# A change to a kernel

A Trainium2 kernel in Tile. Each change is traced through the code before it is run; then its result is given, and at the end why.

## The inputs

From the reference program:

~~~python
D_MODEL = 1024
BATCH = 1
SEQ = 1024
DEPTH = 2
GRID_W = 64
CTX_LEN = 256
EPS = 1e-6
FOURIER_GROUPS = 4
FOURIER_DIM = D_MODEL // 2
FOURIER_GROUP_DIM = FOURIER_DIM // FOURIER_GROUPS
SSD_D_INNER = D_MODEL
SSD_HEAD_DIM = 64
SSD_HEADS = SSD_D_INNER // SSD_HEAD_DIM
SSD_GROUPS = 2
SSD_STATE = 128
SSD_GN = SSD_GROUPS * SSD_STATE
SSD_CONV = 5
SSD_CONV_DIM = SSD_D_INNER + 2 * SSD_GN
SSD_CHUNK = 128
EVEN_IN = FOURIER_DIM + SSD_D_INNER + SSD_CONV_DIM + 2 * SSD_HEADS
EVEN_MIX = FOURIER_DIM + SSD_D_INNER
SGU_DIM = D_MODEL
SGU_GROUPS = 4
SGU_GROUP_DIM = SGU_DIM // SGU_GROUPS
CHUNK_ROWS = 2
SGU_CHUNK = CHUNK_ROWS * GRID_W
POOL_WINDOWS = (2, 4, 8, 16)
POOL_GROUPS = len(POOL_WINDOWS)
POOL_DIM = D_MODEL // 2
POOL_GROUP_DIM = POOL_DIM // POOL_GROUPS
ODD_IN = 2 * SGU_DIM + POOL_DIM
ODD_MIX = SGU_DIM + POOL_DIM
D_FF = 4 * D_MODEL
N_EVEN = (DEPTH + 1) // 2
N_ODD = DEPTH // 2
kernel_name = 'hybrid_fourier_ssd_sgu_pool_dit'
~~~

The reference program's inputs, by name, type and shape:

~~~text
x: float32 [1, 1024, 1024]
c: float32 [1, 1024]
ctx: float32 [1, 256, 1024]
c_ctx: float32 [1024]
ada_w: float32 [2, 1024, 6144]
ada_b: float32 [2, 6144]
mix_norm_g: float32 [2, 1024]
ffn_norm_g: float32 [2, 1024]
ffn_w1: float32 [2, 1024, 4096]
ffn_w2: float32 [2, 4096, 1024]
ev_w_in: float32 [1, 1024, 3104]
ev_conv_w: float32 [1, 5, 1536]
ev_conv_b: float32 [1, 1536]
ev_dt_bias: float32 [1, 2, 16]
ev_a_log: float32 [1, 2, 16]
ev_d_skip: float32 [1, 16]
ev_ssd_norm_g: float32 [1, 1024]
ev_w_out: float32 [1, 1536, 1024]
od_w_in: float32 [1, 1024, 2560]
od_sgu_ln_g: float32 [1, 1024]
od_sgu_ln_b: float32 [1, 1024]
od_w_s: float32 [1, 4, 128, 128]
od_b_s: float32 [1, 4, 128]
od_pool_w: float32 [1, 4, 128, 128]
od_pool_scale: float32 [1, 512]
od_w_out: float32 [1, 1536, 1024]
final_g: float32 [1024]
~~~

## The kernel

This version passes the check below. Parts that the changes do not touch are left out, as marked.

~~~python
from contextlib import ExitStack
import numpy as np
import concourse.bass as bass
import concourse.tile as tile
from concourse import mybir
from concourse._compat import with_exitstack
F32 = mybir.dt.float32
F32R = mybir.dt.float32r
AF = mybir.ActivationFunctionType
ALU = mybir.AluOpType
PSUM = bass.MemoryType.PSUM
DRAM = bass.MemoryType.DRAM
P = 128
D = 1024
L = 1024
LC = 256
KT = D // P
EPS = 1e-6
HALF = 512
DFF = 4096
NH = 16
HP = 64
F_DIM = 512
Z0 = F_DIM
X0 = Z0 + D
# ... lines 26 to 28 left out
NCH = L // P
# ... lines 30 to 32 left out
def _row_layout():
    at = 0
    for name, n in (
        ("mix_g", 16), ("ffn_g", 16), ("ada_b", 96),
        ("conv_w", 60), ("conv_b", 12), ("ln_g", 8), ("ln_b", 8), ("pool_scale", 4),
        ("final_g", 8), ("ssd_g", 8),
    ):
        ROWS[name] = at
        at += n
    return at
N_ROWS = _row_layout()
def constants():
    i = np.arange(P)
    ident = np.eye(P)
    up = (i[:, None] <= i[None, :]).astype(np.float64)
    lo = (i[:, None] >= i[None, :]).astype(np.float64)
    ups = (i[:, None] < i[None, :]).astype(np.float64)
    los = (i[:, None] > i[None, :]).astype(np.float64)
    ones = np.ones((P, P))
    cmat = np.concatenate([ident, up, lo, ups, los, ones], 1)
    ang = 2 * np.pi * ((i[:, None] * i[None, :]) % P) / P
    sc = 1.0 / np.sqrt(P * L)
    cdft = np.concatenate([np.cos(ang) * sc, np.sin(ang) * sc], 1)
    n = np.arange(L // 4)
    ke = np.arange(0, 516, 2)
    ko = np.arange(1, 512, 2)
    ae = 2 * np.pi * ((n[:, None] * ke[None, :]) % L) / L
    ao = 2 * np.pi * ((n[:, None] * ko[None, :]) % L) / L
# ... lines 61 to 73 stand in the diff
    def fetch(self, n):
        while len(self.got) < min(n, len(self.loads)):
            self.got.append(self.loads[len(self.got)]())
    def take(self):
        self.fetch(self.at + self.depth + 1)
        w, self.got[self.at] = self.got[self.at], None
        self.at += 1
        return w
class ConvIn:
    def __init__(self, trunk, w, extra):
        self.trunk, self.w = trunk, w
        pool, bufs = (extra, 1) if extra else (trunk.xrp, 3)
        t = self.t = pool.tile([P, L + 4], F32, tag="xr", name="xr", bufs=bufs)
        trunk.nc.vector.memset(t[:, 0:2], 0.0)
        trunk.nc.vector.memset(t[:, L + 2:L + 4], 0.0)
    def half(self, hf, h):
        ps = self.trunk.gemm_tile(self.w, 0, h, HALF)
        self.trunk.nc.scalar.copy(self.t[:, 2 + hf * HALF:2 + (hf + 1) * HALF], ps)
class Norm:
# ... lines 93 to 95 left out
    def add(self, src):
# ... lines 97 to 109 left out
        pt = t.ps()
# ... lines 111 to 116 left out
    def scale(self):
# ... lines 118 to 122 left out
        self.steps = self._split()
    def _split(self):
        t = self.trunk
        n = self.ss.shape[-1]
        tmp = lambda: t.tp.tile([P, HALF], F32, tag="nt", name="nt", bufs=3)
# ... lines 128 to 130 left out
    def split(self, n=KT):
        for _ in range(n):
            next(self.steps, None)
# ... lines 134 to 148 left out
class IntoOut:
# ... lines 150 to 155 left out
        self.norm, self.todo = Norm(trunk, None, None, None), []
# ... lines 157 to 162 left out
    def store(self, o, t0, q):
        t = self.trunk
        t.nc.sync.dma_start(t.out[0, t0:t0 + P, q * HALF:(q + 1) * HALF], o)
# ... lines 166 to 205 left out
class Trunk:
    def __init__(self, ctx, tc, a, out):
        self.ctx, self.tc, self.nc, self.a, self.out = ctx, tc, tc.nc, a, out
    def pool(self, name, bufs=1, side=None, space=None, stack=None):
        kw = {"space": space} if space is not None else {}
        if side is not None:
            kw["side"] = side
        if space is None:
            kw["reuse_waits"] = "tile"
        return (stack or self.ctx).enter_context(self.tc.tile_pool(name=name, bufs=bufs, **kw))
    def ps(self):
        t = self.pm.tile([P, 512], F32, tag="m", name="psm")
        return t
    def pgemm(self):
        t = self.pg.tile([P, 512], F32, tag="g", name="psg")
        return t
    def mm(self, out, lhsT, rhs, start=True, stop=True):
        self.nc.tensor.matmul(out, lhsT=lhsT, rhs=rhs, start=start, stop=stop)
    def mm3(self, out, lh, ll, rh, rl, start, stop):
        self.mm(out, lh, rh, start, False)
        self.mm(out, lh, rl, False, False)
        self.mm(out, ll, rh, False, stop)
    def transpose(self, out, in_, ident=None):
        self.nc.tensor.transpose(out, in_, self.ident if ident is None else ident)
    def split(self, hi, lo, x):
        self.nc.scalar.copy(hi, x)
        self.nc.vector.tensor_tensor(lo, x, hi.bitcast(F32), ALU.subtract)
    def wload(self, src, kt, cols, pool=None):
        raw = self.wp.tile([P, kt, cols], F32, tag="wraw", name="wraw", bufs=2)
        self.nc.sync.dma_start(raw, src)
        pool = pool or self.wp
        hi = pool.tile([P, kt, cols], F32R, tag="whi", name="whi")
        lo = pool.tile([P, kt, cols], F32R, tag="wlo", name="wlo")
        self.split(hi, lo, raw)
        return [(hi[:, k, :], lo[:, k, :]) for k in range(kt)]
    def wcols(self, w, c0, pool=None):
        r = []
        for k0 in range(0, w.shape[0], D):
            k1 = min(k0 + D, w.shape[0])
            r += self.wload(w[k0:k1, c0:c0 + P].rearrange("(k p) c -> p k c", p=P), (k1 - k0) // P, P, pool)
        return r
    def wrow(self, w, r0):
        return self.wload(w[r0:r0 + P, :].rearrange("(k p) c -> p k c", p=P), 1, w.shape[1])
    def setup(self):
        nc, a = self.nc, self.a
        self.cp = self.pool("consts")
        self.dp = self.pool("dram", space=DRAM)
        cp = self.cp
        cmat = cp.tile([P, 6 * P], F32, name="cmat")
        nc.sync.dma_start(cmat, a["cmat"])
        s = lambda n: cmat[:, n * P:(n + 1) * P]
        self.ident, self.up, self.lo, self.ups, self.los, self.ones = (s(n) for n in range(6))
# ... lines 258 to 264 left out
        self.cols = cp.tile([P, 2, P], F32, name="cols")
        self.silu = cp.tile([P, KT, 2], F32, name="silu")
# ... lines 267 to 281 left out
        pt = self.ps()
        self.transpose(pt[:, :16], crow, self.ident[:16, :16])
        nc.scalar.activation(self.silu, pt[:, :16].rearrange("p (j t) -> p t j", j=2), AF.Silu)
    def load_rows(self, sp):
        nc, a = self.nc, self.a
        rows = sp.tile([P, 2, P], F32, name="rows")
# ... lines 288 to 306 left out
    def ada_first(self, s, sp, hook=None):
# ... lines 308 to 317 left out
    def ada_first_finish(self, s, acc, sp):
        nc = self.nc
        for n in range(2):
# ... lines 321 to 327 left out
            bias = self.colv("ada_b", s * KT + 4 * n, 4)
# ... lines 329 to 333 left out
    def ada_sums(self, layer, part, sp, rows=1):
        for _ in self.ada_steps(layer, part, sp, acc := sp.tile([P, D], F32, tag="aacc", name="aacc", bufs=2), rows):
            pass
        return acc
    def ada_steps(self, layer, part, sp, acc, rows, tag="araw", bufs=None):
        nc = self.nc
        w = self.a["ada_w"][layer]
        cols = D // 2 * rows
# ... lines 342 to 352 left out
    def ada_finish(self, layer, part, sp, acc):
        nc = self.nc
        pt = self.ps()
# ... lines 356 to 359 left out
        if part in (1, 4):
            name, slot = ("mix_g", 2 * layer) if part == 1 else ("ffn_g", 2 * layer + 1)
# ... lines 362 to 371 left out
    def scaled(self, srcs, n, r, amul, tmps):
        for k in range(KT):
            t = tmps()[:, :n]
            self.nc.vector.scalar_tensor_tensor(t, srcs[k], amul[:, k:k + 1], r, ALU.mult, ALU.mult)
            yield t
    def shifted(self, ts, shift, alloc):
        outs = []
        for k, t in enumerate(ts):
            hi, lo = alloc(), alloc()
            self.nc.scalar.activation(hi, t, AF.Identity, bias=shift[:, k:k + 1])
            self.nc.vector.scalar_tensor_tensor(lo, t, shift[:, k:k + 1], hi.bitcast(F32), ALU.add, ALU.subtract)
            outs.append((hi, lo))
        return outs
    def modulate(self, srcs, n, r, amul, shift, tmps, alloc):
        return self.shifted(self.scaled(srcs, n, r, amul, tmps), shift, alloc)
    def gemm_tile(self, w, c, rhs, n, order=None):
        ps = self.pgemm()
        last = len(rhs) - 1
        s = slice(c * P, (c + 1) * P)
        for i, k in enumerate(order or range(len(rhs))):
            self.mm3(ps[:, :n], w[k][0][:, s], w[k][1][:, s], *rhs[k], i == 0, i == last)
        return ps[:, :n]
    def layer0_mixer(self):
        nc, a = self.nc, self.a
        dp = self.dp
        self.lat_d = dp.tile([D, L], F32, name="lat_d")
# ... lines 398 to 472 stand in the diff
            hp0 = self.pool("h0", bufs=16, stack=hs)
            xp = self.pool("start", bufs=1, side="right", stack=xs)
            tmp = lambda: xp.tile([P, 512], F32, tag="mt", name="mt", bufs=2)
            def tokens(src, t0, n):
                nt = n // P
                ss = xp.tile([P, 8], F32, tag="ss", name="ss", bufs=3)
                xts = []
                for c in range(nt):
                    xt = xp.tile([P, D], F32, tag="xin", name="xin", bufs=4)
                    nc.sync.dma_start(xt, src[t0 + c * P:t0 + (c + 1) * P, :])
                    for q in range(2):
                        junk = xp.tile([P, 512], F32, tag="junk", name="junk")
                        nc.scalar.activation(junk, xt[:, q * 512:(q + 1) * 512], AF.Square,
                                             accum_out=ss[:, q * 4 + c:q * 4 + c + 1])
                    xts.append(xt)
                ts = []
                for k in range(KT):
# ... lines 490 to 492 left out
                    t = xp.tile([P, HALF], F32, tag="xt", name="xt", bufs=12)
                    (nc.vector.tensor_copy if k % 2 else nc.scalar.copy)(t[:, :n], pt[:, :n])
                    ts.append(t[:, :n])
# ... lines 496 to 502 left out
            def store(ts, hf):
                for k in range(KT):
                    nc.sync.dma_start(self.lat_d[k * P:(k + 1) * P, hf * HALF:(hf + 1) * HALF], ts[k])
            with ExitStack() as st:
                sp = self.pool("adaf", bufs=1, stack=st)
# ... lines 508 to 514 left out
                pre = []
# ... lines 516 to 525 left out
            pool = self.pool("h1", bufs=16, stack=hs)
            hcp = self.pool("hc", bufs=16, stack=hcs)
            self.xrp = self.pool("xr", bufs=3, stack=body)
            cin = [self.conv_in(None if i < 3 else wx) for i in range(4)]
            for c in cin[:3]:
                c.half(0, h[0])
            x1, r1 = tokens(a["x"][0], HALF, HALF)
            cin[3].half(0, h[0])
            store(x0, 0)
            h.append(self.modulate(x1, HALF, self.spread(r1, HALF, tmp()), self.amul[:, 0, :], self.ada[:, 0, :], tmp,
                                   halloc(HALF)))
            for c in cin[:2]:
                c.half(1, h[1])
            pool = hcp
            xc, rc = tokens(a["ctx"][0], 0, LC)
            store(x1, 1)
            hc = self.modulate(xc, LC, self.spread(rc, LC, tmp()), self.amul[:, 4, :], self.adac[:, 0, :], tmp, halloc(LC))
            for c in cin[2:]:
                c.half(1, h[1])
        return h, hc, self.pool("conv", bufs=2, stack=body), cin
    def halves(self, half):
        w = []
        def run(hf):
            if not w:
# ... lines 550 to 561 stand in the diff
            self.nc.scalar.copy(ft, self.gemm_tile(w, 0, h[hf], HALF))
            self.nc.scalar.dma_start(self.f_d[ct * P:(ct + 1) * P, hf * HALF:(hf + 1) * HALF], ft)
        return self.halves(half)
    def l0_params(self, sm):
        nc, a = self.nc, self.a
# ... lines 567 to 572 stand in the diff
        pt = self.ps()
        for c in range(nt):
            self.transpose(pt[:, c * P:(c + 1) * P], src[:, c * P:(c + 1) * P])
        t = sp.tile([P, nt * P], F32, tag="tok", name="tok", bufs=3)
        nc.scalar.copy(t, pt[:, :nt * P])
        nc.scalar.dma_start(dst.rearrange("(c t) d -> t c d", t=P), t.rearrange("t (c d) -> t c d", d=P))
    def conv_in(self, extra=None):
        return ConvIn(self, self.ws.take(), extra)
    def conv_out(self, ct, cin, hc, ap, cv):
        nc = self.nc
        parts = [(self.conv(ct, cin.t, L, ap, "cacc"), 0, L)]
        if ct < 10:
            t = cv.tile([P, LC + 4], F32, tag="xc", name="xc")
            nc.vector.memset(t[:, 0:2], 0.0)
            nc.vector.memset(t[:, LC + 2:LC + 4], 0.0)
            nc.scalar.copy(t[:, 2:2 + LC], self.gemm_tile(cin.w, 0, hc, LC))
            parts.append((self.conv(ct, t, LC, cv, "cctx"), L, LC))
        if ct >= 8:
            nc.gpsimd.dma_start(self.bc_d[ct - 8], parts[0][0])
        def tokens():
            for acc, t0, n in parts if ct < 10 else []:
                for s in range(0, n, 512):
                    m = min(512, n - s)
# ... lines 596 to 607 stand in the diff
        acc = pool.tile([P, n], F32, tag=tag, name=tag, bufs=2 if n == L else 1)
        nc.scalar.activation(acc, xr[:, 0:n], AF.Copy, scale=cw(0))
        for k in range(1, 5):
            nc.vector.scalar_tensor_tensor(acc, xr[:, k:k + n], cw(k), acc, ALU.mult, ALU.add)
        nc.scalar.activation(acc, acc, AF.Silu, bias=self.col("conv_b", ct))
        return acc
    def dt_path(self, w_in, h, hc, cv, sp, sm):
        nc = self.nc
        nchunk = NCH + NCC
        raw = sp.tile([P, KT, 32], F32, name="dtraw", bufs=1)
        nc.scalar.dma_start(raw, w_in[:, DT0:DT0 + 32].rearrange("(k p) c -> p k c", p=P))
        wdt = sp.tile([P, KT, P], F32R, name="wdt", bufs=1)
        nc.vector.memset(wdt.bitcast(F32)[:, :, 64:128], 0.0)
        nc.scalar.copy(wdt[:, :, 0:32], raw)
        nc.vector.tensor_tensor(wdt[:, :, 32:64], raw, wdt[:, :, 0:32].bitcast(F32), ALU.subtract)
        t64 = cv.tile([P, nchunk, 64], F32, tag="cacc", name="t64")
        at = 0
        for rhs, m in ((h[0], HALF), (h[1], HALF), (hc, LC)):
            ps = self.pgemm()
            for k in range(KT):
                for j in range(2):
                    self.mm(ps[:, :m], wdt[:, k, :], rhs[k][j], k == 0 and j == 0, k == KT - 1 and j == 1)
            dtT = cv.tile([64, HALF], F32, tag="tok", name="dtT", bufs=3)
            nc.scalar.copy(dtT[:, :m], ps[:64, :m])
# ... lines 632 to 637 left out
        mk = lambda name, tag=None, pool=sm: pool.tile([P, nchunk, 32], F32, name=name, tag=tag or name, bufs=1)
        tm = lambda name, tag: mk(name, name, sp)
        v = tm("dv", "cr0")
        bcast = lambda t: t.unsqueeze(1).to_broadcast([P, nchunk, 32])
        nc.vector.tensor_tensor(v, t64[:, :, 0:32], t64[:, :, 32:64], ALU.add)
        nc.vector.tensor_tensor(v, v, bcast(self.dtbias), ALU.add)
        s2, p = tm("ds2", "cr1"), tm("dp", "mm")
        ex = [sp.tile([P, nchunk + 1, 32], F32, name=n, bufs=1) for n in ("dex0", "dex1")]
        nc.scalar.dma_start(ex[0][:, nchunk, :], self.a["ev_a_log"][0].rearrange("d h -> (d h)").partition_broadcast(P))
        s, e = ex[0][:, :nchunk, :], ex[1][:, :nchunk, :]
        nc.vector.tensor_scalar(s, v, -1.0, None, ALU.mult)
        nc.vector.tensor_tensor(s, s, v, ALU.min)
        nc.scalar.activation(ex[1], ex[0], AF.Exp)
        nc.vector.tensor_scalar(s, e, 2.0, None, ALU.add)
        nc.vector.reciprocal(s, s)
        nc.vector.tensor_tensor(s, s, e, ALU.mult)
        nc.vector.tensor_tensor(s2, s, s, ALU.mult)
        nc.vector.tensor_scalar(p, s2, 1.0 / 15.0, None, ALU.mult)
        for m in (13, 11, 9, 7, 5, 3):
            nc.vector.scalar_tensor_tensor(p, p, 1.0 / m, s2, ALU.add, ALU.mult)
        nc.vector.scalar_tensor_tensor(p, p, 1.0, s, ALU.add, ALU.mult)
        nc.vector.tensor_scalar(v, v, 0.0, None, ALU.max)
        self.dt = mk("dt")
        nc.vector.scalar_tensor_tensor(self.dt, p, 2.0, v, ALU.mult, ALU.add)
# ... lines 662 to 672 stand in the diff
                if ex:
# ... lines 674 to 689 stand in the diff
        v3 = lambda t: t.rearrange("p (h q) -> p h q", q=HP)
        def load(c):
            xt = sb.tile([P, 512], F32, tag="xt", name="xt", bufs=3)
            nc.sync.dma_start(xt, self.xb_d[c * P:(c + 1) * P, g * 512:(g + 1) * 512])
# ... lines 694 to 702 stand in the diff
        def step(prev, ps, c, d):
            dst = sb.tile([P, 512], F32, tag="hf", name="hf", bufs=3)
            if prev is None:
                nc.vector.tensor_copy(dst, ps)
            else:
# ... lines 708 to 793 stand in the diff
            nc.scalar.activation(zt, y1, AF.Square, accum_out=ss)
            nc.gpsimd.tensor_scalar(ss, ss, 1.0 / 512, EPS, ALU.mult, ALU.add)
# ... lines 796 to 820 stand in the diff
        nc.sync.dma_start(cd, a["cdft"])
        sd = fp.tile([P, 2, 1028], F32, name="sd", bufs=1)
        nc.sync.dma_start(sd, a["sdft"].rearrange("(n p) k -> p n k", p=P))
        fe = fp.tile([P, 516], F32, name="fe", bufs=1)
        fo = fp.tile([P, 516], F32, name="fo", bufs=1)
# ... lines 826 to 832 stand in the diff
            fold = fp.tile([P, 4, 256], F32, name="fold")
            for q, (t, op) in enumerate(((fe, ALU.add), (fe, ALU.subtract), (fo, ALU.subtract), (fo, ALU.add))):
                nc.vector.tensor_tensor(fold[:, q, :], t[:, :256], t[:, 512:256:-1], op)
            nc.vector.tensor_copy(fold[:, 3, 0:1], fo[:, 256:257])
            pt = self.ps()
            self.mm(pt[:, 0:1], cd[:, :P], fe[:, 256:257])
            mid = fp.tile([P, 2], F32, tag="mid", name="mid")
            nc.vector.tensor_copy(mid[:, 0:1], pt[:, 0:1])
            nc.vector.tensor_scalar(mid[:, 1:2], mid[:, 0:1], -1.0, None, ALU.mult)
            st = []
            for b in range(2):
                pt = self.ps()
                for q in range(4):
                    self.mm(pt[:, q * P:(q + 1) * P], fold[:, q, b * P:(b + 1) * P], cd[:, (q % 2) * P:(q % 2 + 1) * P])
                t = fp.tile([P, 4, P], F32, tag="fst", name="fst", bufs=2)
                nc.scalar.copy(t, pt.rearrange("p (q k) -> p q k", k=P))
                st.append(t)
            return st, mid, fp.tile([P, L], F32, tag="fy", name="fy")
        def second(g, odd, st, mid, y):
            for q, off, w, n in (((2, 516, 256, 256),) if odd else ((0, 0, 258, 257),)):
                pa, pb = self.ps(), self.ps()
                for r, ps in enumerate((pa, pb)):
# ... lines 855 to 868 left out
        got = {}
# ... lines 870 to 877 left out
    def out_proj(self, layer, y, extra):
        nc = self.nc
        lat = [[None] * 2 for _ in range(KT)]
        order = [(ct, hf) for hf in range(2) for ct in (0, 1)]
# ... lines 882 to 887 left out
        for ct, hf in order:
# ... lines 889 to 908 left out
    def load_y(self, tiles, y, alloc, gain=None, halves=(0, 1)):
        nc = self.nc
        for hf in halves:
            for k in tiles:
                t = self.ytmp()
                nc.sync.dma_start(t, self.y_d[k * P:(k + 1) * P, hf * HALF:(hf + 1) * HALF])
                hi, lo = alloc(), alloc()
# ... lines 916 to 922 left out
    def ffn(self, layer, lat, norms, extra, after):
# ... lines 924 to 927 left out
        def up(cs):
# ... lines 929 to 931 left out
            order = [(q, hf) for q in range(len(tiles)) for hf in range(2)]
            if len(cs) > 1:
                order = [(q, hf) for hf in range(2) for q in range(len(tiles))]
            for i, (q, hf) in enumerate(order):
# ... lines 936 to 945 left out
                hi, lo = self.alloc_r(), self.alloc_r()
# ... lines 947 to 951 left out
        def down(rs):
            wt = [self.ws.take()[0] for _ in range(2 * len(rs))]
            order = [(ct, hf, slice(0, HALF)) for ct in range(KT) for hf in range(2)]
            if len(rs) > 1:
                order = [(ct, hf, sl) for hf, sl in after.blocks for ct in range(KT)]
# ... lines 957 to 976 left out
    def layer1_mixer(self, norms, close_lat):
# ... lines 978 to 990 left out
        def v_gemm(cb, hf, hook=None):
# ... lines 992 to 1008 left out
        with ExitStack() as st:
# ... lines 1010 to 1026 left out
            edge = vp.tile([P, 4, 2, 8], F32, name="edge")
# ... lines 1028 to 1052 left out
            for g in range(4):
                wt = self.ws.take()
                r = POOL_R[g]
                W = L + 2 * r
                pp = vp.tile([P, L + 16], F32, tag="pp", name="pp")
# ... lines 1058 to 1110 left out
        self.pg = self.pool("pg", bufs=ng, space=PSUM, stack=stack)
        self.pm = self.pool("pm", bufs=8 - ng, space=PSUM, stack=stack)
    def run(self):
        self.setup()
        a = self.a
        with ExitStack() as st:
            self.psum(2, st)
            base, y = self.layer0_mixer()
        self.actB = self.pool("actB", bufs=16)
        base.close()
        self.psum(4, self.ctx)
        self.wp = self.pool("w", bufs=5, side="right")
        self.ws = Stream(self.weight_order())
        lstack = ExitStack()
        def open_lat():
            self.lp = self.pool("lat", bufs=16, side="right", stack=lstack)
            tp = self.tp = self.pool("tmp", bufs=2, side="right", stack=lstack)
            self.ytmp = lambda: tp.tile([P, HALF], F32, tag="nt", name="yraw", bufs=3)
        open_lat()
        self.load_y(range(8, 12), y, self.alloc_r, "ssd_g")
        lat, norms = self.out_proj(0, y, [(0, 3), (0, 4), (0, 5)])
        nxt = self.norms(2, 6)
        self.ffn(0, lat, norms, [(1, part) for part in range(6)], IntoNorm(self, nxt))
        y = self.layer1_mixer(nxt, lstack.close)
        open_lat()
        self.load_y(range(8), y, self.alloc_h)
        lat, norms = self.out_proj(1, y, [])
        self.ffn(1, lat, norms, [], IntoOut(self))
        lstack.close()
    def weight_order(self):
        a = self.a
        cols = lambda w, c0: (lambda: self.wcols(w, c0))
# ... lines 1143 to 1181 left out
~~~

## The check

Each version is built for the chip and then run in the instruction-level simulator with its race detector on. The run must end, and the outputs must be finite and agree with the reference within bounds. A version can fail by a data race, a semaphore race, a deadlock, NaN or inf, wrong values, a read of memory that it has not written, or a refusal by the build. The simulator fills memory that was never written with NaN and refuses most reads of bytes that still belong to an earlier tile. Tile gives a tile its slot at its first write; tiles of one tag take their slots in the order in which the code first writes them, while other ready work may be reordered; a deadlock over slots is found when the kernel is built.

## Change 1, to the kernel above

~~~diff
--- before.py
+++ after.py
@@ -61,13 +61,18 @@
     so = np.sin(ao)
     so[0] = np.sin(np.pi * ko / 2)
     sdft = np.concatenate([np.cos(ae), np.sin(ae), np.cos(ao), so], 1)
+    ind = np.zeros((4, 32, 8, P))
+    for q in range(3):
+        for h in range(8):
+            ind[:, 3 + q * 8 + h, h, :] = 1.0
     edge = np.zeros((4, 2, 8))
     for g, r in enumerate(POOL_R):
         for e in range(r):
             edge[g, 0, e] = 1.0 / (r + 1 + e)
             edge[g, 1, e] = 1.0 / (2 * r - e)
     f = lambda a: np.ascontiguousarray(a.astype(np.float32))
-    return {"cmat": f(cmat), "cdft": f(cdft), "sdft": f(sdft), "edge": f(edge.reshape(1, 64))}
+    return {"cmat": f(cmat), "cdft": f(cdft), "sdft": f(sdft), "edge": f(edge.reshape(1, 64)),
+            "ind": f(ind.reshape(P, 8 * P))}
 class Stream:
     def __init__(self, loads, depth=1):
         self.loads, self.depth, self.got, self.at = loads, depth, [], 0
@@ -398,75 +403,96 @@
         self.y_d = dp.tile([1536, L], F32, name="y_d")
         self.xb_d = dp.tile([L + LC, D + 256], F32, name="xb_d")
         self.bc_d = dp.tile([4, P, L], F32, name="bc_d")
-        self.z_d = dp.tile([L, D], F32, name="z_d")
         self.f_d = dp.tile([F_DIM, L], F32, name="f_d")
-        self.cum_d = dp.tile([32, L], F32, name="cum_d")
+        self.row_d = dp.tile([3, 32, L], F32R, name="row_d")
+        self.col_d = dp.tile([3, 32, L], F32R, name="col_d")
         self.hb_d = dp.tile([2, NCH, P, 512], F32, name="hb_d")
         self.m_d = dp.tile([2, NCH, P, 1024], F32, name="m_d")
         w_in = a["ev_w_in"][0]
         base, body, hs, hcs = ExitStack(), ExitStack(), ExitStack(), ExitStack()
         self.wp = self.pool("w0", bufs=3, side="right", stack=base)
         sm = self.pool("l0small", side="right", stack=base)
-        seq = [X0 + P * ct for ct in (8, 9, 10, 11)] + [Z0, Z0 + P] + [X0 + P * ct for ct in range(6)]
-        seq += [Z0 + P * 2, X0 + P * 6, Z0 + P * 3, X0 + P * 7]
-        seq += [Z0 + P * ct for ct in range(4, 8)] + [P * ct for ct in range(4)]
+        seq = [X0 + P * ct for ct in (8, 9, 10, 11)] + [0, P] + [X0 + P * ct for ct in range(4)] + [2 * P]
+        seq += [X0 + P * ct for ct in range(4, 7)] + [3 * P, X0 + P * 7]
+        loads = [lambda c0=c0, i=i: self.wcols(w_in, c0, wx if i < 2 else None) for i, c0 in enumerate(seq)]
+        zw = lambda k0, c0: w_in[k0:k0 + 2 * P, c0:c0 + 512].rearrange("(k p) c -> p k c", p=P)
+        loads += [lambda k0=k0, c0=c0: self.wload(zw(k0, c0), 2, 512, None if k0 < D // 2 else wz)
+                  for c0 in (Z0, Z0 + 512) for k0 in range(0, D, 2 * P)]
+        self.ws = Stream(loads)
         with ExitStack() as st:
             wx = self.pool("w0x", bufs=2, side="right", stack=st)
-            self.ws = Stream([lambda c0=c0, i=i: self.wcols(w_in, c0, wx if i < 2 else None) for i, c0 in enumerate(seq)])
             h, hc, cv, cin = self.startup(hs, hcs, body, wx)
             adp = self.pool("ada0", bufs=2, side="right", stack=st)
             self.l0_params(sm)
             out = [self.conv_out(8, cin[0], hc, cv, cv), self.conv_out(9, cin[1], hc, cv, cv)]
-            for f in self.z_tile(0, h, cv):
+            for f in self.f_tile(0, h, cv):
                 f()
             for o in out:
                 o()
             out = [self.conv_out(ct, c, hc, adp, cv) for ct, c in ((10, cin[2]), (11, cin[3]))]
-            for f in self.z_tile(1, h, cv):
+            for f in self.f_tile(1, h, cv):
                 f()
             self.dt_path(w_in, h, hc, cv, adp, sm)
         sb = self.pool("ssdb", bufs=2, side="right", stack=base)
-        z = lambda ct, zp: self.z_tile(ct, h, zp)
-        x = lambda ct: self.conv_tile(ct, h, hc, cv)
         with ExitStack() as st:
-            pp = self.pool("prep", bufs=2, side="right", stack=st)
-            m = lambda g, c: self.ssd_prep(g, c, pp)
-            for ct in range(4):
-                for f in x(ct) + m(0, ct):
-                    f()
-            fill = x(4) + m(0, 4) + x(5) + m(0, 5) + z(2, cv) + x(6) + m(0, 6) + z(3, cv) + x(7) + m(0, 7)
-            self.interleave(self.ssd_backward(0, sb), 7, fill)
+            self.conv_phase(h, hc, cv, sb, sm, self.pool("prep", bufs=2, side="right", stack=st))
             body.close()
             hcs.close()
+        wz = self.pool("wz", bufs=2, side="right", stack=base)
         sp = self.pool("ssd", bufs=2, side="right", stack=base)
         y = [[None] * 12, [None] * 12]
-        parts = []
+        self.interleave(self.ssd_forward(0, h, sb, sp), (0, 16, self.steps(self.ssd_backward(1, sb))))
         with ExitStack() as st:
-            zp = self.pool("zf", bufs=2, side="right", stack=st)
-            self.ytmp = lambda: zp.tile([P, HALF], F32, tag="zt", name="yraw")
-            with ExitStack() as st2:
-                pp = self.pool("prep2", bufs=2, side="right", stack=st2)
-                m = [self.ssd_prep(1, c, pp) for c in range(NCH)]
-                fill = z(4, zp) + m[0] + m[1] + z(5, zp) + m[2] + m[3] + z(6, zp) + m[4] + m[5]
-                self.interleave(self.ssd_forward(0, sb, sp), 16, fill)
-                self.interleave(self.ssd_backward(1, sb), 7, z(7, zp) + m[6] + m[7])
             fp = self.pool("four", bufs=1, side="right", stack=st)
+            self.ytmp = lambda: fp.tile([P, HALF], F32, tag="yraw", name="yraw", bufs=2)
             four = self.fourier(fp)
             def open_act():
                 hs.close()
                 self.actA = self.pool("actA", bufs=32)
-            f = [self.f_tile(ct, h, zp) for ct in range(4)]
             ly = lambda k, hf, gain=None: (lambda: self.load_y([k], y, self.alloc_h, gain, [hf]))
-            fill = f[0] + four[0] + f[1] + four[1] + f[2] + f[3] + [open_act]
-            fill += [ly(4, 0, "ssd_g")] + four[2] + [ly(4 + k, 0, "ssd_g") for k in range(1, 4)] + four[3]
-            fill += [ly(4 + k, 1, "ssd_g") for k in range(4)]
-            fill += [ly(k, hf) for hf in range(2) for k in range(4)]
-            self.interleave(self.ssd_forward(1, sb, sp), 16, fill)
+            fill = four[0] + four[1] + four[2] + four[3]
+            last = [open_act] + [ly(4 + k, 0, "ssd_g") for k in range(4)] + [ly(k, 0) for k in range(4)]
+            last += [ly(4 + k, 1, "ssd_g") for k in range(4)] + [ly(k, 1) for k in range(4)]
+            self.interleave(self.ssd_forward(1, h, sb, sp), (0, 13, fill), (13, 16, last))
         return base, y
-    def interleave(self, steps, n, fill):
+    def steps(self, gen):
+        n = next(gen)
+        return [lambda: next(gen, None) for _ in range(n)]
+    def conv_phase(self, h, hc, cv, sb, sm, pp):
+        x = [self.conv_tile(ct, h, hc, cv) for ct in range(8)]
+        pre = self.matrices(pp)
+        f2, f3 = self.f_tile(2, h, cv), self.f_tile(3, h, cv)
+        bw = self.steps(self.ssd_backward(0, sb))
+        run = lambda fs: [f() for f in fs]
+        quarter = lambda: pre.pop(0)() if pre else None
+        for ct in range(9):
+            if ct < 8:
+                x[ct][0]()
+            quarter()
+            if ct:
+                x[ct - 1][2]()
+            quarter()
+            if ct < 8:
+                x[ct][1]()
+            quarter()
+            quarter()
+            if ct:
+                x[ct - 1][3]()
+            quarter()
+            for f in ({3: f2, 6: f3}.get(ct, [])):
+                f()
+                quarter()
+            if ct > 4:
+                run(bw[:4])
+                bw = bw[4:]
+        run(bw)
+        run(pre)
+    def interleave(self, steps, *fills):
         for i, _ in enumerate(steps):
-            for f in fill[len(fill) * i // n:len(fill) * (i + 1) // n]:
-                f()
+            for a, b, fs in fills:
+                if a <= i < b:
+                    for f in fs[len(fs) * (i - a) // (b - a):len(fs) * (i - a + 1) // (b - a)]:
+                        f()
     def startup(self, hs, hcs, body, wx):
         nc, a = self.nc, self.a
         with ExitStack() as xs:
@@ -550,12 +576,6 @@
                 w.append(self.ws.take())
             half(w[0], hf)
         return [lambda: run(0), lambda: run(1)]
-    def z_tile(self, ct, h, zp):
-        def half(w, hf):
-            zt = zp.tile([P, HALF], F32, tag="zt", name="zt")
-            self.nc.scalar.activation(zt, self.gemm_tile(w, 0, h[hf], HALF), AF.Silu)
-            self.to_tokens(zt, 4, self.z_d[hf * HALF:(hf + 1) * HALF, ct * P:(ct + 1) * P], zp)
-        return self.halves(half)
     def f_tile(self, ct, h, zp):
         def half(w, hf):
             ft = zp.tile([P, HALF], F32, tag="zt", name="ft")
@@ -567,6 +587,7 @@
         self.dskip = sm.tile([P, NH], F32, name="dskip")
         nc.scalar.dma_start(self.dskip, a["ev_d_skip"][0].partition_broadcast(P))
         self.dtbias = sm.tile([P, 32], F32, name="dtbias")
+        self.diag = sm.tile([P, NCH, NH], F32, name="diag")
         nc.scalar.dma_start(self.dtbias, a["ev_dt_bias"][0].rearrange("d h -> (d h)").partition_broadcast(P))
     def to_tokens(self, src, nt, dst, sp):
         nc = self.nc
@@ -596,12 +617,12 @@
                     self.to_tokens(acc[:, s:s + m], m // P, self.xb_d[t0 + s:t0 + s + m, ct * P:(ct + 1) * P], cv)
         return tokens
     def conv_tile(self, ct, h, hc, cv):
-        cin = []
+        cin, out = [], []
         def half(hf):
             if not cin:
                 cin.append(self.conv_in())
             cin[0].half(hf, h[hf])
-        return [lambda: half(0), lambda: half(1), lambda: self.conv_out(ct, cin[0], hc, cv, cv)()]
+        return [lambda: half(0), lambda: half(1), lambda: out.append(self.conv_out(ct, cin[0], hc, cv, cv)), lambda: out[0]()]
     def conv(self, ct, xr, n, pool, tag):
         nc = self.nc
         cw = lambda k: self.col("conv_w", k * 12 + ct)
@@ -662,11 +683,12 @@
         dta, aneg = tm("dta", "mm"), ex[1][:, nchunk, :]
         nc.vector.tensor_scalar(aneg, aneg, -1.0, None, ALU.mult)
         nc.vector.tensor_tensor(dta, self.dt, bcast(aneg), ALU.mult)
-        self.cum, self.ncum, self.ecum, self.dtte, self.dec = (mk(n) for n in ("cum", "ncum", "ecum", "dtte", "dec"))
+        self.ecum, self.dtte, self.dec = (mk(n) for n in ("ecum", "dtte", "dec"))
+        cum = tm("cum", "cum")
         te = tm("te", "y1")
         for d, (inc, strict) in enumerate(((self.up, self.los), (self.lo, self.ups))):
             sl = slice(d * 16, d * 16 + 16)
-            for m, dst, ex in ((inc, self.cum, False), (strict, te, True), (self.ones, self.dec, True)):
+            for m, dst, ex in ((inc, cum, False), (strict, te, True), (self.ones, self.dec, True)):
                 pt = self.ps()
                 self.mm(pt[:, :nchunk * 16], m, dta[:, :, sl])
                 src = pt[:, :nchunk * 16].rearrange("p (c h) -> p c h", h=16)
@@ -674,16 +696,24 @@
                     nc.scalar.activation(dst[:, :, sl], src, AF.Exp)
                 else:
                     nc.vector.tensor_copy(dst[:, :, sl], src)
-        nc.vector.tensor_scalar(self.ncum, self.cum, -1.0, None, ALU.mult)
-        nc.scalar.activation(self.ecum, self.cum, AF.Exp)
+        nc.scalar.activation(self.ecum, cum, AF.Exp)
         nc.vector.tensor_tensor(self.dtte, self.dt, te, ALU.mult)
+        bj = tm("bj", "cr0")[:, :NCH, :]
+        nc.vector.tensor_scalar(bj, self.dt[:, :NCH, :], 1e-37, None, ALU.max)
+        nc.scalar.activation(bj, bj, AF.Ln)
+        nc.vector.tensor_tensor(bj, bj, cum[:, :NCH, :], ALU.subtract)
         for q in range(2):
-            pt = self.ps()
-            for c in range(4):
-                self.transpose(pt[:32, c * P:(c + 1) * P], self.cum[:, q * 4 + c, :])
-            cumT = cv.tile([32, HALF], F32, tag="tok", name="cumT", bufs=3)
-            nc.vector.tensor_copy(cumT, pt[:32, :])
-            nc.gpsimd.dma_start(self.cum_d[:, q * HALF:(q + 1) * HALF], cumT)
+            for src, dst in ((cum, self.row_d), (bj, self.col_d)):
+                pt = self.ps()
+                for c in range(4):
+                    self.transpose(pt[:32, c * P:(c + 1) * P], src[:, q * 4 + c, :])
+                part = [cv.tile([32, HALF], F32R, tag="tok", name="part", bufs=3) for k in range(3)]
+                rest = sp.tile([32, HALF], F32, tag="rest", name="rest", bufs=1)
+                self.split(part[0], rest, pt[:32, :])
+                nc.scalar.copy(part[1], rest)
+                nc.vector.tensor_tensor(part[2], rest, part[1].bitcast(F32), ALU.subtract)
+                for k in range(3):
+                    nc.gpsimd.dma_start(dst[k, :, q * HALF:(q + 1) * HALF], part[k])
     def ssd_tools(self, g, sb):
         nc = self.nc
         hb = lambda t, c, d: t[:, c, d * 16 + g * 8:d * 16 + g * 8 + 8].unsqueeze(2).to_broadcast([P, 8, HP])
@@ -694,9 +724,11 @@
             bt = sb.tile([P, P], F32, tag="bt", name="bt", bufs=3)
             nc.sync.dma_start(bt, self.xb_d[c * P:(c + 1) * P, D + g * P:D + (g + 1) * P])
             return xt, bt
-        def state(xt, bt, c, d):
-            xd = sb.tile([P, 512], F32, tag="xd", name="xd")
+        def weigh(xt, c, d):
+            xd = sb.tile([P, 512], F32, tag="xd", name="xd", bufs=3)
             nc.vector.tensor_tensor(v3(xd), v3(xt), hb(self.dtte, c, d), ALU.mult)
+            return xd
+        def state(bt, xd):
             ps = self.ps()
             self.mm(ps, bt, xd)
             return ps
@@ -708,86 +740,146 @@
                 nc.vector.tensor_tensor(v3(dst), v3(prev), hb(self.dec, c, d), ALU.mult)
                 nc.vector.tensor_tensor(dst, dst, ps, ALU.add)
             return dst
-        return hb, v3, load, state, step
+        return hb, v3, load, weigh, state, step
     def ssd_backward(self, g, sb):
-        _, _, load, state, step = self.ssd_tools(g, sb)
-        x8, x9 = load(8), load(9)
-        bw = step(None, state(*x9, 9, 1), 9, 1)
-        bw = step(bw, state(*x8, 8, 1), 8, 1)
-        for c in range(NCH - 1, -1, -1):
-            self.nc.gpsimd.dma_start(self.hb_d[g, c], bw)
-            if c:
-                bw = step(bw, state(*load(c), c, 1), c, 1)
+        _, _, load, weigh, state, step = self.ssd_tools(g, sb)
+        yield 2 * (NCH - 1) + 1
+        order = [9, 8] + list(range(NCH - 1, 0, -1))
+        bw = None
+        nxt = load(order[0])
+        for i, c in enumerate(order):
+            xt, bt = nxt
+            if i + 1 < len(order):
+                nxt = load(order[i + 1])
+            xd = weigh(xt, c, 1)
+            if c < NCH:
                 yield
-    def ssd_prep(self, g, c, pp):
+            bw = step(bw, state(bt, xd), c, 1)
+            if c <= NCH:
+                self.nc.gpsimd.dma_start(self.hb_d[g, (c if c < NCH else NCH) - 1], bw)
+                yield
+    def matrices(self, pp):
         nc = self.nc
-        cs = slice(c * P, (c + 1) * P)
-        got = []
-        def begin():
-            bc = pp.tile([P, 2, P], F32, tag="bc", name="bc")
-            nc.sync.dma_start(bc, self.bc_d.rearrange("(k g) p t -> g p k t", g=2)[g][:, :, cs])
+        left = pp.tile([P, L], F32R, name="left", bufs=1)
+        right = [pp.tile([P, 8 * P], F32R, name=f"right{i}", bufs=1) for i in range(2)]
+        raw = pp.tile([P, 8 * P], F32, tag="raw", name="indraw", bufs=1)
+        nc.sync.dma_start(raw, self.a["ind"])
+        for t in right:
+            nc.scalar.copy(t, raw)
+        nc.scalar.copy(left, self.ones.unsqueeze(1).to_broadcast([P, 8, P]))
+        rows = self.row_d.rearrange("r (d g h) t -> g d r h t", d=2, g=2)
+        cols = self.col_d.rearrange("r (d g h) t -> g d r h t", d=2, g=2)
+        at = lambda g, d: 32 * (2 * g + d)
+        for g in range(2):
+            for d in range(2):
+                for r in range(3):
+                    b = at(g, d) + 3 + r * 8
+                    nc.gpsimd.dma_start(left[b:b + 8, :], cols[g, d, r])
+        upto = self.up.bitcast(mybir.dt.uint32).unsqueeze(1).to_broadcast([P, 4, P])
+        bcv = self.bc_d.rearrange("(k g) p t -> g p k t", g=2)
+        slot = [None] * 40
+        def load(c):
+            cs = slice(c * P, (c + 1) * P)
+            r = []
+            for g in range(2):
+                for d in range(2):
+                    nc.gpsimd.dma_start(right[c % 2][at(g, d):at(g, d) + 3, :].rearrange("r (h t) -> r h t", t=P),
+                                        rows[g, d][:, :, cs])
+                bc = pp.tile([P, 2, P], F32, tag="bc", name="bc", bufs=4)
+                nc.sync.dma_start(bc, bcv[g][:, :, cs])
+                r.append(bc)
+            return r
+        def begin(c, g, bc):
             pg = self.ps()
             self.mm(pg[:, :P], bc[:, 0, :], bc[:, 1, :])
-            gu = pp.tile([P, P], F32, tag="gu", name="gu")
-            gl = pp.tile([P, P], F32, tag="gl", name="gl")
-            nc.vector.tensor_tensor(gu, pg[:, :P], self.up, ALU.mult)
-            nc.vector.tensor_tensor(gl, pg[:, :P], self.lo, ALU.mult)
-            got.extend((gu, gl))
-        def quarter(q):
-            gu, gl = got
-            h0 = g * 8 + q * 4
-            at = lambda t, d, j: t[:, c, d * 16 + h0 + j:d * 16 + h0 + j + 1]
-            cr = pp.tile([P, 2, 4, P], F32, tag="cr", name="cr")
+            gs = pp.tile([P, P], F32, tag="gs", name="gs")
+            nc.scalar.copy(gs, pg[:, :P])
+            junk = pp.tile([P, P], F32, tag="junk", name="junk", bufs=1)
+            gd = pp.tile([P, 1], F32, tag="gd", name="gd")
+            nc.vector.scalar_tensor_tensor(junk, pg[:, :P], 1.0, self.ident, ALU.mult, ALU.mult, accum_out=gd)
+            nc.vector.scalar_tensor_tensor(self.diag[:, c, g * 8:g * 8 + 8], self.dt[:, c, 16 + g * 8:24 + g * 8], gd,
+                                           self.dskip[:, g * 8:g * 8 + 8], ALU.mult, ALU.add)
+            return gs
+        def expo(c, g, q):
+            ex = [self.ps().rearrange("p (h i) -> p h i", i=P) for _ in range(2)]
             for d in range(2):
-                nc.sync.dma_start(cr[:, d], self.cum_d[d * 16 + h0:d * 16 + h0 + 4, cs].partition_broadcast(P))
+                b = at(g, d)
+                self.mm(ex[d], left[b:b + 27, c * P:(c + 1) * P], right[c % 2][b:b + 27, q * 512:(q + 1) * 512])
+            return ex
+        def decay(ex):
+            nc.vector.copy_predicated(ex[1], upto, ex[0])
             m = pp.tile([P, 4, P], F32, tag="mm", name="mm", bufs=3)
-            for j in range(4):
-                nc.scalar.activation(cr[:, 0, j, :], cr[:, 0, j, :], AF.Identity, bias=at(self.ncum, 0, j))
-                nc.vector.scalar_tensor_tensor(cr[:, 1, j, :], cr[:, 1, j, :], at(self.cum, 1, j), cr[:, 0, j, :],
-                                               ALU.subtract, ALU.min)
-                nc.scalar.activation(m[:, j, :], gl, AF.Copy, scale=at(self.dt, 1, j))
-                nc.vector.scalar_tensor_tensor(m[:, j, :], gu, at(self.dt, 0, j), m[:, j, :], ALU.mult, ALU.add)
-            nc.scalar.activation(cr[:, 1], cr[:, 1], AF.Exp)
-            nc.vector.tensor_tensor(m, m, cr[:, 1], ALU.mult)
+            nc.scalar.activation(m, ex[1], AF.Exp)
+            return m
+        def finish(c, g, q, m, gs):
+            nc.vector.tensor_tensor(m, m, gs.unsqueeze(1).to_broadcast([P, 4, P]), ALU.mult)
             nc.gpsimd.dma_start(self.m_d[g, c][:, q * 512:(q + 1) * 512], m.rearrange("p h i -> p (h i)"))
-        return [lambda: (begin(), quarter(0)), lambda: quarter(1)]
-    def ssd_forward(self, g, sb, sp):
+        todo = [(c, g, q) for c in range(NCH) for g in range(2) for q in range(2)]
+        got, gs, bcs = {}, {}, {0: load(0)}
+        def run(i):
+            if i >= 2:
+                c, g, q = todo[i - 2]
+                finish(c, g, q, got.pop(i - 2), gs[c, g])
+            if i < len(todo):
+                c, g, q = todo[i]
+                if q == 0:
+                    gs[c, g] = begin(c, g, bcs[c][g])
+                ex = expo(c, g, q)
+            if i >= 1 and i <= len(todo):
+                got[i - 1] = decay(got[i - 1])
+            if i < len(todo):
+                got[i] = ex
+                if q == 0 and g == 1 and c + 1 < NCH:
+                    bcs[c + 1] = load(c + 1)
+        return [lambda i=i: run(i) for i in range(len(todo) + 2)]
+    def ssd_forward(self, g, h, sb, sp):
         nc = self.nc
-        hb, v3, load, state, step = self.ssd_tools(g, sb)
+        hb, v3, load, weigh, state, step = self.ssd_tools(g, sb)
         tmp = lambda tag, bufs=2: sp.tile([P, 512], F32, tag=tag, name=tag, bufs=bufs)
-        x8, x9 = load(8), load(9)
-        hf = step(None, state(*x8, 8, 0), 8, 0)
-        hf = step(hf, state(*x9, 9, 0), 9, 0)
-        def prep(c):
-            cs = slice(c * P, (c + 1) * P)
+        zw = [self.ws.take() for _ in range(4)]
+        def loads(c):
             xt, bt = load(c)
             ct = sp.tile([P, P], F32, tag="ct", name="ct")
-            nc.sync.dma_start(ct, self.bc_d[2 + g][:, cs])
-            m = sp.tile([P, 8, P], F32, tag="ml", name="ml", bufs=2)
+            nc.sync.dma_start(ct, self.bc_d[2 + g][:, c * P:(c + 1) * P])
+            m = sp.tile([P, 8, P], F32, tag="ml", name="ml")
             nc.sync.dma_start(m, self.m_d[g, c].rearrange("p (h i) -> p h i", i=P))
+            hbt = tmp("hb")
+            nc.sync.dma_start(hbt, self.hb_d[g, c])
+            return xt, bt, ct, m, hbt
+        def gate(c):
+            ps = self.pgemm()
+            hf, ts = c // 4, slice(c % 4 * P, (c % 4 + 1) * P)
+            for k in range(KT):
+                self.mm3(ps, h[hf][k][0][:, ts], h[hf][k][1][:, ts], *zw[k // 2][k % 2], k == 0, k == KT - 1)
+            return ps
+        def silu(ps):
+            zt = tmp("z")
+            nc.scalar.activation(zt, ps, AF.Silu)
+            return zt
+        def skip(c, xt):
             yx = tmp("yx")
             for j in range(8):
                 o = slice(j * HP, (j + 1) * HP)
-                nc.scalar.activation(yx[:, o], xt[:, o], AF.Copy, scale=self.dskip[:, g * 8 + j:g * 8 + j + 1])
-            zt, hbt = tmp("z"), tmp("hb")
-            nc.sync.dma_start(hbt, self.hb_d[g, c])
-            nc.sync.dma_start(zt, self.z_d[cs, g * 512:(g + 1) * 512])
-            return xt, bt, ct, m, yx, zt, hbt
-        def main(c, hf, xt, bt, ct, m, yx, zt, hbt):
+                nc.scalar.activation(yx[:, o], xt[:, o], AF.Copy, scale=self.diag[:, c, g * 8 + j:g * 8 + j + 1])
+            return yx
+        def products(c, hf, xt, bt, ct, m, hbt, xd):
             pd = self.ps()
             for j in range(8):
                 o = slice(j * HP, (j + 1) * HP)
                 self.mm(pd[:, o], m[:, j, :], xt[:, o])
+            ps = state(bt, xd) if c < NCH - 1 else None
+            po = []
+            for s in (hf, hbt):
+                po.append(self.ps())
+                self.mm(po[-1], ct, s)
+            return pd, ps, po
+        def combine(c, hf, yx, zt, pd, ps, po):
+            nxt = step(hf, ps, c, 0) if c < NCH - 1 else None
             y1 = tmp("y1")
             nc.vector.tensor_tensor(y1, yx, pd, ALU.add)
-            nxt = None
-            if c < NCH - 1:
-                nxt = step(hf, state(xt, bt, c, 0), c, 0)
-            for d, hs in enumerate((hf, hbt)):
-                po = self.ps()
-                self.mm(po, ct, hs)
+            for d in range(2):
                 y2 = tmp("y2")
-                nc.vector.tensor_tensor(v3(y2), v3(po), hb(self.ecum, c, d), ALU.mult)
+                nc.vector.tensor_tensor(v3(y2), v3(po[d]), hb(self.ecum, c, d), ALU.mult)
                 nc.vector.tensor_tensor(y1, y1, y2, ALU.add)
             nc.vector.tensor_tensor(y1, y1, zt, ALU.mult)
             ss = sp.tile([P, 1], F32, tag="ss", name="ss")
@@ -796,25 +888,43 @@
             nc.gpsimd.tensor_tensor(ss, ss, self.nhalf, ALU.pow)
             nc.scalar.activation(y1, y1, AF.Copy, scale=ss)
             return nxt, y1
-        def tail(c, y1):
+        def store(c, y1):
             cs = slice(c * P, (c + 1) * P)
             pt = self.ps()
             for j in range(4):
                 self.transpose(pt[:, j * P:(j + 1) * P], y1[:, j * P:(j + 1) * P])
-            yo = tmp("y2")
+            yo = tmp("yo")
             nc.scalar.copy(yo, pt)
             nc.gpsimd.dma_start(self.y_d[F_DIM + g * 512:F_DIM + (g + 1) * 512, cs].rearrange("(k p) t -> p k t", p=P),
                                 yo.rearrange("p (k t) -> p k t", t=P))
-        ready, done = prep(0), None
+        hf = None
+        for c in (8, 9):
+            xt, bt = load(c)
+            hf = step(hf, state(bt, weigh(xt, c, 0)), c, 0)
+        cur = loads(0)
+        zt = silu(gate(0))
+        xd, yx = weigh(cur[0], 0, 0), skip(0, cur[0])
+        done = None
         for c in range(NCH):
-            nxt = prep(c + 1) if c + 1 < NCH else None
+            more = c + 1 < NCH
+            if more:
+                nxt = loads(c + 1)
+                zp = gate(c + 1)
             yield
-            hf, y1 = main(c, hf, *ready)
+            p = products(c, hf, *cur, xd)
+            if more:
+                zn = silu(zp)
+            y = (yx, zt)
+            if more:
+                xd, yx = weigh(nxt[0], c + 1, 0), skip(c + 1, nxt[0])
+            hf, y1 = combine(c, hf, *y, *p)
             if done is not None:
-                tail(c - 1, done)
-            ready, done = nxt, y1
+                store(c - 1, done)
+            done = y1
+            if more:
+                cur, zt = nxt, zn
             yield
-        tail(NCH - 1, done)
+        store(NCH - 1, done)
     def fourier(self, fp):
         nc, a = self.nc, self.a
         cd = fp.tile([P, 256], F32, name="cd", bufs=1)
@@ -826,7 +936,7 @@
         for t in (fe, fo):
             nc.vector.memset(t[:, 512:516], 0.0)
         def first(g):
-            ft = fp.tile([P, L], F32, name="ft")
+            ft = fp.tile([P, L], F32, tag="fy", name="ft")
             nc.sync.dma_start(ft, self.f_d[g * P:(g + 1) * P, :])
             nc.vector.tensor_tensor(fe[:, :512], ft[:, :512], ft[:, 512:], ALU.add)
             nc.vector.tensor_tensor(fo[:, :512], ft[:, :512], ft[:, 512:], ALU.subtract)
~~~

### Trace

1. The hunks, in order.
   - `constants` adds `ind`, [128, 1024].
   - `layer0_mixer` drops `z_d` and `cum_d`, and adds `row_d` and `col_d` (F32R, [3, 32, L]). It reorders the weight stream, adds four 2x512 z loads per group, adds pool `wz` and `conv_phase`, and gives `interleave` ranges.
   - `z_tile` goes; `diag` is added in `sm`.
   - `conv_tile` now has four parts.
   - `dt_path` builds ln(dt) - cum and stores three-way splits.
   - `ssd_tools` splits off `weigh`. `ssd_backward` yields its own count and loads one chunk ahead.
   - `matrices` replaces `ssd_prep`, with tiles `left`, `right`, `ex`, `mm`, `gs` and `bc`.
   - `ssd_forward` computes z itself on tag `g`.
   - `fourier` puts `ft` on tag `fy`.

2. Is the weight stream consumed in its order? `seq` holds X8..X11, F0, F1, X0..X3, F2, X4..X6, F3, X7, which is 16 entries. Startup takes four, then F0 and F1. `conv_phase` takes X0..X3 at ct 0..3, F2 at the end of ct 3, X4..X6, F3 at the end of ct 6, then X7. The orders agree. Taking entry 15 prefetches entry 16, whose `k0=0` selects `wp`, so `wz` is not needed before it exists. Forward 0 takes 16..19 and prefetches 20: `wp` holds 16, 17 and 20 (3 slots), `wz` holds 18 and 19 (2 slots). Entry 21 waits for the last gate of forward 0, which needs nothing from entry 21.

3. Do conv weights exceed three slots? At ct=4, X4 is taken and X5 prefetched while X3 waits for `x[3][2]()`; F2 is finished. That holds three. At ct=3, F2's take leaves X3, F2 and X4. Both fit.

4. Do the row and column matrices line up? `at(g,d)` is 0, 32, 64 or 96. Rows b..b+2 of `left` are ones, and in `right` they hold the three cum parts for (h, t). Rows b+3+8r+h of `left` hold part r of the column term, and `ind` is 1 there only for head h. A K=27 product gives cum_i + ln dt_j - cum_j for each head, with j on partitions. `q*512` selects four heads. The row order `(d g h)` equals d*16+g*8+h, as in `dt`. Rows b+27..b+31 are not read.

5. Are those operands legal? Starts 0/32/64/96 are the row tiles the Trainium skill's TensorE page allows. Transfers to F32R tiles go through `nc.gpsimd.dma_start`, which the skill's DMA page requires for a cast, and it counts a float32r destination as one. Two row tiles of one tiling mode may not write one bank and quadrant together; `ex[0]` and `ex[1]` are two tiles of tag `m`, each a full 2 KiB bank.

6. Can the unselected exponent overflow? `copy_predicated(ex[1], upto, ex[0])` picks forward where j<=i and keeps backward below the diagonal. Both kept exponents stay at or below ln dt apart from rounding, since cum differences there are non-positive. `Exp` runs only after the selection. Clamping dt at 1e-37 keeps `Ln` finite. The instruction has one PSUM source, with its mask in SBUF.

7. Is the diagonal counted in both directions? The selection takes only forward at j=i. `gd` is the diagonal of B^T C, and `diag = dt[:, c, 16+...] * gd + dskip` restores the backward term, applied in `skip`. `diag` is written for all 8 chunks and both groups because the `quarter()` calls run the 34 steps.

8. Pipeline slots in `matrices`: `run(0)` writes ex0. `run(1)` writes ex1, then decays ex0. `run(2)` finishes item 0, begins the next group, writes ex2 and decays ex1. `run(33)` only finishes item 31. At most two `ex` pairs plus one `pg` are live, five of six banks; transposes and states of other work release by themselves. `gs` made in run i is last read in run i+3, and the third comes at i+4, so two slots suffice. `bc` holds two chunks in four slots. `right[c % 2]` alternates, and its overwrite is ordered against chunk c-2's matmuls by Tile's tile dependencies.

9. Are the DRAM sources ready? `bc_d` is complete after tiles 8..11. Backward 0 starts at ct=5, after `x[3][3]()` at ct=4, so columns 0..511 of `xb_d` are stored. Four steps at each of ct 5..8 cover its 15.

10. Backward count: c = 9 yields nothing, c = 8 once, c = 7..1 twice each, 15 in all, equal to `2 * (NCH - 1) + 1`. Chunk 8 stores `hb_d[g,7]`; chunk 1 stores `hb_d[g,0]`. All eight are written before their forward reads.

11. Can forward 0 beside backward 1 deadlock on `xt`/`bt` with three slots? Forward holds chunks c and c+1 and backward holds x, so load x-1 is a fourth tile. It waits, but `weigh` of x and `state(bt, xd)` need only written tiles and free a slot. `products(c)` likewise needs nothing from the waiting load. Tag `hf` has one live per direction plus one new, three. `xd` fits too. No cycle forms.

12. Forward rotation: `z`, `yx` and `y1` hold two each; `products` holds four of six `m` banks and `store` takes one. Gate uses `g`, two banks. For c=7, `ps` is None and `combine` skips `step`. The last gate, for chunk 7, is issued before yield 12; `open_act` comes at index 13. No h read follows `hs.close()`. Fourier stores finish by index 12, before the loads of `y_d` rows 0..511.

13. `ft` and `y` share one `fy` slot: `ft` of g is read into `fe`/`fo` before y's first write. The next `ft` waits for y's store; the step list of `four` is left out, while the caller runs it group by group.

14. Space when `actB` opens, in bytes: actA 65536, actB 32768, w0 32768, ssdb 19968, wz 16384, ssd 33792 plus `ss`, l0small 5824, total 207040. `cmat` and `cols` add 4096, making 211136 against about 208 KiB. Hidden constants have about 1.8 KB; the visible one, `silu`, takes 64. In the Fourier phase the printed `fp` tiles sum to about 29 KB instead of actB's 32. The sum closes narrowly, with unseen lines left.

15. One more operand: `nc.scalar.copy(left, ...to_broadcast([P, 8, P]))` has a 2-D output and a 3-D input of equal element count, 1024. The engine streams elements in order, and the Trainium skill does not say that ranks must match. It writes ones everywhere, as intended.

16. No traced access fails. The riskiest new access is the 27-row matmul pair on `left`/`right` with its predicated merge; it is closed by full initialisation from `raw` and `ones` followed by the row and column loads. Residual risk is build refusal on space or operand form. The forecast is a pass.

Verdict before the run: it passes the check (chance of passing: 72 in 100).

### Result

The version passed the check.

## Why change 1 passed

A near version produced NaN or inf:

~~~text
NonfiniteError: y_d_80 has 65536 nan elements, 100%
~~~

From that version to this one:

~~~diff
--- before.py
+++ after.py
@@ -413,6 +413,6 @@
         self.wp = self.pool("w0", bufs=3, side="right", stack=base)
         sm = self.pool("l0small", side="right", stack=base)
-        seq = [X0 + P * ct for ct in (8, 9, 10, 11)] + [0, P] + [X0 + P * ct for ct in range(3)] + [2 * P]
-        seq += [X0 + P * ct for ct in range(3, 6)] + [3 * P] + [X0 + P * ct for ct in range(6, 8)]
+        seq = [X0 + P * ct for ct in (8, 9, 10, 11)] + [0, P] + [X0 + P * ct for ct in range(4)] + [2 * P]
+        seq += [X0 + P * ct for ct in range(4, 7)] + [3 * P, X0 + P * 7]
         loads = [lambda c0=c0, i=i: self.wcols(w_in, c0, wx if i < 2 else None) for i, c0 in enumerate(seq)]
         zw = lambda k0, c0: w_in[k0:k0 + 2 * P, c0:c0 + 512].rearrange("(k p) c -> p k c", p=P)
@@ -442,5 +442,5 @@
         sp = self.pool("ssd", bufs=2, side="right", stack=base)
         y = [[None] * 12, [None] * 12]
-        self.interleave(self.ssd_forward(0, h, sb, sp), 16, list(self.steps(self.ssd_backward(1, sb))))
+        self.interleave(self.ssd_forward(0, h, sb, sp), (0, 16, self.steps(self.ssd_backward(1, sb))))
         with ExitStack() as st:
             fp = self.pool("four", bufs=1, side="right", stack=st)
@@ -454,5 +454,5 @@
             last = [open_act] + [ly(4 + k, 0, "ssd_g") for k in range(4)] + [ly(k, 0) for k in range(4)]
             last += [ly(4 + k, 1, "ssd_g") for k in range(4)] + [ly(k, 1) for k in range(4)]
-            self.interleave(self.ssd_forward(1, h, sb, sp), 16, fill, (13, last))
+            self.interleave(self.ssd_forward(1, h, sb, sp), (0, 13, fill), (13, 16, last))
         return base, y
     def steps(self, gen):
@@ -488,13 +488,10 @@
         run(bw)
         run(pre)
-    def interleave(self, steps, n, fill, late=(0, [])):
-        at, more = late
-        m = n - at
+    def interleave(self, steps, *fills):
         for i, _ in enumerate(steps):
-            for f in fill[len(fill) * i // n:len(fill) * (i + 1) // n]:
-                f()
-            if i >= at:
-                for f in more[len(more) * (i - at) // m:len(more) * (i - at + 1) // m]:
-                    f()
+            for a, b, fs in fills:
+                if a <= i < b:
+                    for f in fs[len(fs) * (i - a) // (b - a):len(fs) * (i - a + 1) // (b - a)]:
+                        f()
     def startup(self, hs, hcs, body, wx):
         nc, a = self.nc, self.a
~~~

The most fragile point is the order of the Fourier stores and the `y_d` loads. The near version called `self.interleave(self.ssd_forward(1, h, sb, sp), 16, fill, (13, last))`. It spread `fill` over trips 0 to 15 while `last` began at 13. `last` has 17 entries: trip 13 runs `open_act` and four loads of group-0 rows, and trip 14 runs six entries, first `ly(k, 0)` for k 0 to 3. The end of `fill` came only in trip 15. Some Fourier rows were therefore read before the code that writes them had been issued. Tile orders a read only after writes traced before it, so no wait could help.

The message fits: 65536 is 128 x 512, one block loaded by `load_y`, 100% NaN because never written. The likely block is one of the last Fourier group; the step list of `four` is left out.

Here `(0, 13, fill), (13, 16, last)` ends `fill` in trip 12. The `a <= i < b` test enforces it. Rows 512 to 1023 come from forward 0, already exhausted.

The near version's `seq` also put F2 before X3 and F3 before X6, against the takes in `conv_phase`. That would give finite wrong weights, not this NaN. The changed `seq` matches. The rule comes from the code and the message.

The trace in hindsight. The forecast was right. Step 12 decided it: "Fourier stores finish by index 12, before the loads of y_d rows 0..511". Step 2 closed the other repaired fault, the stream order of 16 entries. Recounted: 34 `matrices` steps, 15 backward steps, 207040 and 211136 bytes.

Step 16 ranked the 27-row matmul pair as riskiest; the near run shows the fill ranges failed in practice. Steps 13 and 14 rested partly on left-out lines, and step 15 on an unstated rule about ranks. The pass settles, for the build and simulator, the space, the `fy` sharing and the copy into `left`. Behaviour on a chip is not run.

To carry over. When work is spread by index over the trips of a generator, compute the trip of the last DRAM store and of the first load of those rows, and count stream takes against the load list in the same way.
